# A change to a kernel

A Trainium2 kernel in raw Bass. Each change is traced through the code before it is run; then its result is given, and at the end why.

## The inputs

From the reference program:

~~~python
D_MODEL = 1024
BATCH = 1
SEQ = 512
DEPTH = 2
GRID_W = 64
CTX_LEN = 256
POOL_W = 256
POOL_WINDOWS = (2, 4, 8, 16)
POOL_GROUP = POOL_W // len(POOL_WINDOWS)
CONV_W = 256
CONV_K = 31
DIFF_W = 256
DIFF_HEADS = 4
DIFF_DH = DIFF_W // (2 * DIFF_HEADS)
NA_W = 256
NA_HEADS = 4
NA_DH = NA_W // NA_HEADS
NA_ROWS = 8
NA_COLS = 16
D_MIX = POOL_W + CONV_W + DIFF_W + NA_W
D_FF = 2816
N_MOD = 9
ROPE_BASE = 10000.0
EPS = 1e-6
LN_EPS = 1e-5
Q_BLOCK = 128
NEG_INF = -1e30
OFF_POOL = 0
OFF_CONV = OFF_POOL + POOL_W
OFF_DIFF = OFF_CONV + 2 * CONV_W
OFF_NA = OFF_DIFF + 3 * DIFF_W
D_IN = OFF_NA + 3 * NA_W
kernel_name = "hybrid_parallel_mixer_dit_block"
_drawn_inputs = setup_inputs
def setup_inputs(seed: int = 0) -> dict:
    key = jax.random.key(seed)
    ks = jax.random.split(key, 23)
    nrm = lambda k, shape, s: jax.random.normal(k, shape, jnp.float32) * s
    L, D = DEPTH, D_MODEL
    return {
        'x': nrm(ks[0], (BATCH, SEQ, D), 1.0),
        'c': nrm(ks[1], (BATCH, D), 1.0),
        'ctx': nrm(ks[2], (BATCH, CTX_LEN, D), 1.0),
        'c_ctx': nrm(ks[3], (D,), 1.0),
        'w_mod': nrm(ks[4], (L, D, N_MOD * D), 0.5 * D ** -0.5),
        'b_mod': nrm(ks[5], (L, N_MOD * D), 0.02),
        'g_norm': 1.0 + nrm(ks[6], (L, 3, D), 0.1),
        'ffn_in': nrm(ks[7], (L, 2, D, 2 * D_FF), D ** -0.5),
        'ffn_out': nrm(ks[8], (L, 2, D_FF, D), D_FF ** -0.5),
        'w_in': nrm(ks[9], (L, D, D_IN), D ** -0.5),
        'w_out': nrm(ks[10], (L, D_MIX, D), D_MIX ** -0.5),
        'pool_w': nrm(ks[11], (L, len(POOL_WINDOWS), POOL_GROUP, POOL_GROUP), POOL_GROUP ** -0.5),
        'pool_scale': 1.0 + nrm(ks[12], (L, POOL_W), 0.1),
        'conv_dw': nrm(ks[13], (L, CONV_K, CONV_W), CONV_K ** -0.5),
        'conv_dw_b': nrm(ks[14], (L, CONV_W), 0.02),
        'conv_ln_g': 1.0 + nrm(ks[15], (L, CONV_W), 0.1),
        'conv_ln_b': nrm(ks[16], (L, CONV_W), 0.02),
        'conv_pw': nrm(ks[17], (L, CONV_W, CONV_W), CONV_W ** -0.5),
        'conv_pw_b': nrm(ks[18], (L, CONV_W), 0.02),
        'diff_lambda': nrm(ks[19], (L, 4, DIFF_DH), 0.1),
        'diff_subln_g': 1.0 + nrm(ks[20], (L, 2 * DIFF_DH), 0.1),
        'na_rpb': nrm(ks[21], (L, NA_HEADS, 2 * NA_ROWS - 1, 2 * NA_COLS - 1), 0.1),
        'g_final': 1.0 + nrm(ks[22], (D,), 0.1),
    }
def setup_inputs(seed=0):
    import zlib
    import numpy as np
    out = dict(_drawn_inputs(seed))
    spreads = {}
    factors = {'pool_scale': 2.944,
     'conv_dw_b': 8.0,
     'conv_ln_g': 3.703,
     'conv_ln_b': 23.158,
     'conv_pw_b': 8.0,
     'diff_lambda': 5.851,
     'diff_subln_g': 3.66,
     'na_rpb': 45.157}
    for name, (base, spread) in spreads.items():
        noise = np.random.default_rng([zlib.crc32(name.encode()), seed]).standard_normal(out[name].shape)
        drawn = base * np.exp(spread * noise) if base else spread * noise
        out[name] = jnp.asarray(drawn.astype(out[name].dtype))
    for name, factor in factors.items():
        out[name] = (out[name] * factor).astype(out[name].dtype)
    return out
~~~

## The kernel

This version passes the check below. Parts that the changes do not touch are left out, as marked.

~~~python
import math
import numpy as np
import concourse.bass as bass
from concourse import mybir
F32 = mybir.dt.float32
F32R = mybir.dt.float32r
ALU = mybir.AluOpType
ACT = mybir.ActivationFunctionType
AX_X = mybir.AxisListType.X
P = 128
D = 1024
LAYERS = 2
LAT = 512
CTX = 256
TOK = LAT + CTX
DC = D // P
# ... lines 17 to 19 left out
N_MOD = 9
# ... lines 21 to 30 left out
DH = 64
DIFF_DH = 32
# ... lines 33 to 59 left out
        self.name, self.layer, self.half, self.group = name, layer, half, group
        self.pairs, self.kc, self.tokens, self.first = pairs, kc, tokens, first
        self.next_kc = 0
        self.after_norm = name == "mix_in" or name == "up" and group == 0
def plan_phases():
    out, unit = [], 0
    def add(name, layer, half, group, pairs, kc, tokens):
# ... lines 67 to 72 left out
    for layer in range(LAYERS):
        last = layer == LAYERS - 1
        for half in range(2):
# ... lines 76 to 83 left out
PHASES = plan_phases()
# ... lines 85 to 154 left out
class Tally:
    def __init__(self, engine, sems):
        self.engine, self.sems, self.n = engine, sems, {}
    def wait(self, name, more=1):
        self.n[name] = self.n.get(name, 0) + more
        self.engine.wait_ge(self.sems[name], self.n[name])
    def skip(self, name, more=1):
        self.n[name] = self.n.get(name, 0) + more
# ... lines 163 to 165 left out
def trunk(nc, xT, cond, w_mod, b_mod, gains, g_final, w_up, w_down, w_in, w_out, pool_w, conv_pw,
          conv_vec, conv_taps, lam_in, subln, rpb, consts, rope, pool_inv, masks, out):
    sems = {name: nc.alloc_semaphore(name) for name in SEMAPHORES}
    cursor = [((nc.sbuf_base + 31) // 32) * 32]
    def place(name, shape, dtype=F32, at=None):
        size = 4 * int(np.prod(shape[1:]))
        at = (at + 31) // 32 * 32 if at is not None else None
        if at is None:
            at = cursor[0]
            cursor[0] = at + (size + 31) // 32 * 32
        return nc.alloc_sbuf_tensor_at(name, shape, dtype, offset=at)
# ... lines 177 to 189 left out
    mod_vec = place("mod_vec", [P, 2, LAYERS * N_MOD * DC])
# ... lines 191 to 195 left out
    scale1 = place("scale1", [P, 2, DC])
    gates = place("gates", [P, 2, DC])
    eps_t = place("eps_t", [P, 2])
# ... lines 199 to 209 left out
    nmax = place("nmax", [P, 4])
    esum = place("esum", [P, 4])
# ... lines 212 to 224 stand in the diff
    pool_sb = place("pool_sb", [P, WC, P], at=at_ssq + 4 * WC * W)
    at_y = cursor[0]
    y_hi = place("y_hi", [P, DC, TOK], F32R)
    y_lo = place("y_lo", [P, DC, TOK], F32R)
# ... lines 229 to 235 left out
    first_rows = [place(f"first_rows{i}", [P, 2 * MOD_COLS], at=at_y + c * 4 * TOK) for i, c in enumerate((DC - 1, 2 * DC - 1))]
# ... lines 237 to 261 left out
    ps = nc.alloc_psum_tensor("ps", [P, 8 * 512], F32)
# ... lines 263 to 265 left out
    roots = [turn[:, 0:LAT // 4], turn[:, LAT // 4:LAT // 2]]
    spread = [turn[:, LAT:2 * LAT], turn[:, LAT // 2:LAT]]
# ... lines 268 to 275 left out
    def halves(tokens):
        return ((0, LAT, 0), (LAT, TOK, 1)) if tokens == TOK else ((0, LAT // 2, 0), (LAT // 2, LAT, 0))
# ... lines 278 to 295 left out
    def mod_chunk(layer, i):
        return (layer * N_MOD + i) * DC
# ... lines 298 to 313 left out
    with nc.Block() as block:
        @block.sync
        def _(sp):
# ... lines 317 to 328 left out
            def stack_heads(layer):
                scored = scores_before(layer)
                per_head = diff_scores(layer) // HEADS
                for h in range(HEADS):
# ... lines 333 to 343 left out
                    for s in range(2):
                        c = h // 2
                        rows = slice(DIFF_DH * ((2 * h + s) % 4), DIFF_DH * ((2 * h + s) % 4) + DIFF_DH)
# ... lines 347 to 388 left out
        def _(pool):
# ... lines 390 to 412 left out
            def mixer(layer, mods_before):
                pool.wait_ge(sems["mod_step"], MOD_STEPS * (mods_before - MOD_FIRST))
                pool.dma_start(rope_t[:, :, :], rope).then_inc(sems["rope_tables"], 16)
                pool.wait_ge(sems["norm_sum"], 2 * (2 + 3 * layer))
# ... lines 417 to 422 left out
                pool.wait_ge(sems["y_lo"], y_count(layer, 1))
# ... lines 424 to 426 left out
                def step(instruction):
# ... lines 428 to 431 left out
                for c, inv in enumerate((act_buf, hid_buf)):
# ... lines 433 to 440 left out
                    if c == 0:
                        step(pool.tensor_tensor(pool_a[DH:P, 1:n - 1], pool_b[DH:P, 0:n - 2], pool_b[DH:P, 2:n], ALU.add))
                        halves = (pool_b, pool_a)
                    else:
# ... lines 445 to 447 left out
                        halves = (pool_b, pool_a)
                    for g, buf in enumerate(halves):
                        rows = slice(DH * g, DH * g + DH)
# ... lines 451 to 461 left out
                def mask_band(h, row):
# ... lines 463 to 465 left out
                    pool.tensor_tensor(bands[h][:, :, :], bands[h][:, :, :], m,
                                       (ALU.mult, ALU.add)[row]).then_inc(sems[("band_step", "band_ready")[row]], 1)
# ... lines 468 to 473 left out
                def qk_low(n_split, c):
                    pool.wait_ge(sems["qk_hi"], 4 * layer + n_split + 1)
                    w = TOK if c >= WC or layer < LAYERS - 1 else LAT
                    pool.tensor_tensor(qk_lo[:, c, 0:w], z[:, DIFF_Q + c, 0:w], qk_hi[c][:, 0:w].bitcast(F32),
                                       ALU.subtract).then_inc(sems["qk_lo"], 1)
                pool.wait_ge(sems["rope_done"], layer + 1)
                load_band(HEADS - 1)
                for k, (kind, h, tiles, ctx, last) in enumerate(attention_steps(layer < LAYERS - 1)):
# ... lines 482 to 490 left out
                    e = (k % 2) * 2 + 1
                    t.wait("sums_inverted")
# ... lines 493 to 508 stand in the diff
            for n_phase, (p, (b0, n)) in enumerate(zip(PHASES, MOD_PLAN)):
                if p.name == "mix_in":
# ... lines 511 to 515 left out
                    with loop(pool, b0, b0 + n) as b:
                        fetch_mod(b)
                if p.name == "mix_out" or p.name == "down" and p.group == 1:
# ... lines 519 to 526 stand in the diff
            def split_hi(p, i, s, ahead):
                kc = ahead
                if not kc:
# ... lines 530 to 532 left out
                act.activation(w_hi[s][:, 0:kc, :], raw[s][:, 0:kc, :], ACT.Copy).then_inc(sems["split_hi"], 1)
            def square(src, s, tokens, wait_buffer):
                if wait_buffer is not None:
                    act.wait_ge(sems["sum_squares"], wait_buffer)
                act.activation(sq[s][:, 0:tokens], src, ACT.Square).then_inc(sems["square"], 1)
            def root(tokens, half):
# ... lines 539 to 567 stand in the diff
            def first_copy(j):
                t.wait("first_sum")
                if j >= 2:
                    act.wait_ge(sems["first_turn"], j - 1)
                act.activation(first_rows[j % 2][:, :], first_ps, ACT.Copy).then_inc(sems["first_rows"], 1)
            def first_y():
                (a0, b0, _), (a1, b1, _) = halves(TOK)
# ... lines 575 to 593 stand in the diff
            t.wait("const_rows", 3)
            t.wait("cond_silu")
            act.wait_ge(sems["first_pad"], 14)
            act.activation(cact_pad[:, :, 0:2], cact[:, :, :].rearrange("p t k -> p k t"), ACT.Copy).then_inc(sems["first_pad"], 1)
# ... lines 598 to 600 left out
            ssq_made[0] += DC - 1
            for s in range(2):
# ... lines 603 to 611 stand in the diff
                n = p.tokens
                h0 = hidden[0]
                pair0 = p.first // 2
                def body(i, ahead):
                    act.wait_ge(sems["unit_done"], 2 * i + (p.first + 1))
                    act.activation(like_unit(act_buf[:, 0:n], n, is_flat(p, i)), of_unit(0, n, is_flat(p, i)), ACT.Silu).then_inc(sems["slot_free0"], 1)
                    split_hi(p, i, 0, ahead)
                    split_hi(p, i, 1, ahead)
                    act.wait_ge(sems["slot_free1"], i + (pair0 + 1))
                    act.activation(h_hi[:, i, 0:n], hid_buf[:, 0:n], ACT.Copy).then_inc(sems["hidden_hi"], 1)
                act.wait_ge(sems["y_lo"], y_made[0])
                for a, b, _ in segments(p, mods):
                    if b - a == 1:
                        body(a, p.kc if b < p.pairs else p.next_kc)
# ... lines 626 to 629 left out
            def down(p, mods, squares):
                n = p.tokens
                pair0 = p.first // 2
                s0 = ssq_made[0]
                def body(i, ahead):
                    for s in range(2):
                        split_hi(p, i, s, ahead)
                        if squares:
                            act.wait_ge(sems[slot_free[s]], i + (pair0 + 1))
                            start = isinstance(i, int) and i == 0
                            square(x[:, 2 * i + s, 0:n], s, n, None if start else 2 * i + (s0 + s - 1))
                for a, b, _ in segments(p, mods):
# ... lines 642 to 645 left out
                    else:
                        with loop(act, a, b) as i:
                            body(i, p.kc)
            def down_last(p, norm):
                i, s0 = p.pairs - 1, ssq_made[0]
                (a0, b0, _), (a1, b1, _) = halves(p.tokens)
                for s in range(2):
                    t.wait("updated")
                    act.wait_ge(sems["sum_squares"], s0 + 2 * i + s - 1)
                    act.activation(sq[s][:, a0:b0], x[:, 2 * i + s, a0:b0], ACT.Square).then_inc(sems["square"], 1)
                root(p.tokens, 0)
                def second_square(s):
                    act.wait_ge(sems[slot_free[s]], p.first // 2 + i + 1)
                    act.activation(sq[s][:, a1:b1], x[:, 2 * i + s, a1:b1], ACT.Square).then_inc(sems["square"], 1)
                split_hi(p, i, 0, p.next_kc)
# ... lines 661 to 667 stand in the diff
                    if m < 2:
                        second_square(m)
# ... lines 670 to 679 stand in the diff
                def body(i, tokens, func, ahead):
                    for s in range(2):
# ... lines 682 to 685 left out
                for a, b, tokens in z_segments(p.layer):
                    func = ACT.Sigmoid if a == CONV_G // 2 else ACT.Copy
                    if b - a == 1:
                        body(a, tokens, func, p.kc if b < p.pairs else p.next_kc)
                    else:
                        with loop(act, a, b) as i:
                            body(i, tokens, func, p.kc)
            def mixer(layer):
# ... lines 694 to 697 left out
                def copy_values(k):
                    act.wait_ge(sems["v_turned"], layer * (TOK // P) + k + 1)
                    act.activation(v_sb[:, k, :], turn[:, 0:512], ACT.Copy).then_inc(sems["v_ready0"], 1)
                def qk_hi_part(c):
                    w = TOK if c >= WC else n
                    act.activation(qk_hi[c][:, 0:w], z[:, DIFF_Q + c, 0:w], ACT.Copy).then_inc(sems["qk_hi"], 1)
                def conv_squares():
                    act.wait_ge(sems["pool_d"], WC * (layer + 1))
                    for c in range(WC):
                        t.wait("conv_cent")
                        act.activation((act_buf, hid_buf)[c][:, 0:n], sq[c][:, 0:n], ACT.Square).then_inc(sems["conv_sq"], 1)
                def conv_root_and_pool():
                    t.wait("conv_var")
                    act.activation(rquad[:, 0:n // 4], outs[:, 0:n // 4], ACT.Sqrt, bias=eps_t[:, 1:2], scale=1.0 / W).then_inc(sems["conv_sqrt"], 1)
                    for c in range(WC):
                        t.wait("pool_mm")
                        act.activation(z[:, POOL_U + c, 0:n], (turn, outs)[c][:, 0:n], ACT.Identity,
                                       scale=cvecs[:, layer, 4, c:c + 1]).then_inc(sems["pool_out"], 1)
                def conv_silu():
                    for c in range(WC):
                        t.wait("conv_norm")
                        act.activation(sq[c][:, 0:n], sq[c][:, 0:n], ACT.Silu, bias=cvecs[:, layer, 2, c:c + 1],
                                       scale=cvecs[:, layer, 1, c:c + 1]).then_inc(sems["conv_act"], 1)
                def conv_bias(c):
                    t.wait("conv_pw")
                    act.activation(z[:, 2 * c, 0:n], outs[:, 0:n], ACT.Identity,
                                   bias=cvecs[:, layer, 3, c:c + 1]).then_inc(sems["conv_out"], 1)
# ... lines 725 to 739 left out
                def exponentials(k, s):
                    kind, h, tiles, ctx, _ = steps[k]
# ... lines 742 to 816 left out
                    act.activation(y_hi[:, m, 0:n], mixed[m][:, 0:n], ACT.Copy).then_inc(sems["y_hi"], 1)
# ... lines 818 to 832 left out
        def _(dve):
            t = Tally(dve, sems)
            y_made, ssq_made, squares_made, hidden = [0], [0], [0], [0]
            def split_lo(p, i, s, ahead):
                kc = ahead
# ... lines 838 to 858 left out
            def mod_quarters(b):
                dve.wait_ge(sems["mod_turned"], b - (MOD_FIRST - 1))
                dve.tensor_reduce(mod_quads[:, :], mod_turn[:, :, :].rearrange("p t (n q) -> p (t n) q", q=QUAD), AX_X,
                                  ALU.add).then_inc(sems["mod_quads"], 1)
            def mod_finish(b):
                dve.wait_ge(sems["mod_sum"], b - (MOD_FIRST - 1))
                dve.tensor_tensor(mod_diag[:, :, :], mod_ps.rearrange("p (n a) -> p n a", a=P // QUAD),
                                  quad_of[:, :].rearrange("p (n a) -> p n a", n=1).to_broadcast([P, 4, P // QUAD]),
                                  ALU.mult).then_inc(sems["mod_diagonal"], 1)
                dve.wait_ge(sems["mod_diagonal"], 2 * b - (2 * MOD_FIRST - 1))
                dve.tensor_reduce(mod_out[:, :], mod_diag[:, :, :], AX_X, ALU.add).then_inc(sems["mod_diagonal"], 1)
                dve.wait_ge(sems["mod_diagonal"], 2 * b - (2 * MOD_FIRST - 2))
                dve.tensor_tensor(mod_vec[:, :, bass.ds(2 * b, 2)], mod_out[:, :].rearrange("p (t c) -> p t c", t=2),
                                  mod_bias[:, :, bass.ds(2 * b, 2)].to_broadcast([P, 2, 2]),
                                  ALU.add).then_inc(sems["mod_vec"], 1)
            def add_squares(m_first, s, tokens, made):
                if m_first:
                    dve.tensor_copy(ssq[:, 0:tokens], sq[s][:, 0:tokens]).then_inc(sems["sum_squares"], 1)
                else:
                    dve.wait_ge(sems["sum_squares"], made)
                    dve.tensor_tensor(ssq[:, 0:tokens], ssq[:, 0:tokens], sq[s][:, 0:tokens], ALU.add).then_inc(sems["sum_squares"], 1)
            def invert_root(tokens, half):
# ... lines 881 to 887 stand in the diff
                mods_ready(layer, 3 * norm + 1)
                a = mod_chunk(layer, 3 * norm + 1)
                for tok in range(2):
# ... lines 891 to 919 stand in the diff
                pair0 = p.first // 2
                h0 = hidden[0]
                def body(i, ahead, with_mod):
# ... lines 923 to 928 left out
                    dve.wait_ge(sems["slot_free0"], i + (pair0 + 1))
                    if h0 or not isinstance(i, int) or i:
                        dve.wait_ge(sems["hidden_lo"], i + h0)
                    else:
                        dve.wait_ge(sems["y_lo"], y_made[0])
                    flat = is_flat(p, i)
                    dve.tensor_tensor(like_unit(hid_buf[:, 0:n], n, flat), like_unit(act_buf[:, 0:n], n, flat), of_unit(1, n, flat),
                                      ALU.mult).then_inc(sems["slot_free1"], 1)
                    split_lo(p, i, 1, ahead)
                    dve.wait_ge(sems["hidden_hi"], i + (h0 + 1))
                    dve.tensor_tensor(h_lo[:, i, 0:n], hid_buf[:, 0:n], h_hi[:, i, 0:n].bitcast(F32), ALU.subtract).then_inc(sems["hidden_lo"], 1)
# ... lines 940 to 971 left out
                            dve.wait_ge(sems["square"], 2 * i + (q0 + s + 1))
# ... lines 973 to 983 left out
            def final_half(half):
                a, b, _ = halves(LAT)[half]
# ... lines 986 to 989 left out
            def down_last(p, b0, mods, norm):
# ... lines 991 to 1002 left out
                def add_square(half):
                    lo, hi, _ = parts[half]
                    dve.wait_ge(sems["square"], q0 + 2 * i + 1 + 2 * half)
                    dve.wait_ge(sems["sum_squares"], s0 + 2 * i + half)
                    dve.tensor_tensor(ssq[:, lo:hi], ssq[:, lo:hi], sq[0][:, lo:hi], ALU.add).then_inc(sems["sum_squares"], 1)
# ... lines 1008 to 1021 left out
                if norm is None:
# ... lines 1023 to 1027 left out
                def after(m):
                    if m == 0:
                        second_update(0)
                        split_lo(p, i, 0, p.next_kc)
                    if m == 1:
                        second_update(1)
                    if m == 2:
# ... lines 1035 to 1043 stand in the diff
                taps = [0]
                with_ctx = layer < LAYERS - 1
                conv_out = CONV_OUT if with_ctx else LAT
                def convolve(n):
                    for _ in range(n):
# ... lines 1049 to 1053 left out
                        if k == 0:
                            ins = dve.tensor_scalar(conv_acc[c][:, 0:conv_out], src, w, cvecs[:, layer, 0, c:c + 1], ALU.mult, ALU.add)
# ... lines 1056 to 1060 left out
                def rope(chunk, table):
                    half = DIFF_DH // 4
                    part = z[:, chunk, 0:LAT]
                    dve.stream_shuffle(sq[0][:, 0:LAT], part, [d ^ half for d in range(DIFF_DH)]).then_inc(sems["rope_step"], 1)
                    dve.tensor_tensor(sq[1][:, 0:LAT], part, rope_t[:, table, :], ALU.mult).then_inc(sems["rope_step"], 1)
                    t.wait("rope_step", 2)
                    dve.tensor_tensor(sq[0][:, 0:LAT], sq[0][:, 0:LAT], rope_t[:, table + 1, :], ALU.mult).then_inc(sems["rope_step"], 1)
                    t.wait("rope_step")
                    dve.tensor_tensor(part, sq[1][:, 0:LAT], sq[0][:, 0:LAT], ALU.add).then_inc(sems["rope_step"], 1)
# ... lines 1070 to 1113 left out
            def mixer(layer):
# ... lines 1115 to 1142 left out
                spread = value_jobs(with_ctx)[-2][-1]
                def maxima(k, s):
                    kind, h, tiles, ctx, _ = steps[k]
# ... lines 1146 to 1164 left out
                def scale_probs(k):
                    kind, h, tiles, ctx, _ = steps[k]
# ... lines 1167 to 1208 left out
                for m in MIX_ORDER:
# ... lines 1210 to 1213 left out
                    t.wait("y_hi")
                    dve.tensor_tensor(y_lo[:, m, 0:n], mixed[m][:, 0:n], y_hi[:, m, 0:n].bitcast(F32), ALU.subtract).then_inc(sems["y_lo"], 1)
                y_made[0] += DC
            t.wait("cond_silu")
            def first_split(s):
                dve.wait_ge(sems["split_hi"], s + 1)
                dve.tensor_tensor(w_lo[s][:, 0:DC, :], raw[s][:, 0:DC, :], w_hi[s][:, 0:DC, :].bitcast(F32), ALU.subtract).then_inc(sems["split_lo"], 1)
            def first_mods(j):
                t.wait("first_turn")
                part = slice(2 * j, 2 * j + 2)
                for tok in range(2):
                    dve.tensor_tensor(mod_vec[:, tok, 0:2 * DC].rearrange("p (w m) -> p w m", w=2)[:, :, part], first_out[j][:, :, :, tok],
                                      mod_bias[:, 0, 0:2 * DC].rearrange("p (w m) -> p w m", w=2)[:, :, part],
                                      ALU.add).then_inc(sems["mod_vec"], 1)
                dve.wait_ge(sems["mod_vec"], 2 * j + 2)
                for tok in range(2):
                    ins = dve.scalar_tensor_tensor(scale1[:, tok, part], mod_vec[:, tok, DC + 2 * j:DC + 2 * j + 2], 1.0,
                                                   gain[:, 0, part], ALU.add, ALU.mult)
                ins.then_inc(sems["first_scale"], 1)
            def first_y():
                (a0, b0, _), (a1, b1, _) = halves(TOK)
                for m in range(DC + 1):
# ... lines 1236 to 1259 stand in the diff
                dve.wait_ge(sems["square"], m + 1)
                add_squares(m == 0, m % 2, TOK, m)
# ... lines 1262 to 1269 left out
            dve.tensor_reduce(quad_of[:, :], blocks, AX_X, ALU.add).then_inc(sems["quadsum"], 1)
            dve.tensor_reduce(mod_turn[:, 0, 0:QUAD], ident[:, :].rearrange("p (a q) -> p q a", q=QUAD), AX_X,
                              ALU.add).then_inc(sems["quadsum"], 1)
# ... lines 1273 to 1290 left out
        def _(pe):
            t = Tally(pe, sems)
            y_made, hidden, ssq_made, squares_made = [0], [0], [0], [0]
# ... lines 1294 to 1304 left out
            def norm_reduce(tokens, half):
                a, b, _ = halves(tokens)[half]
                q = (b - a) // 4
                for src, last in ((ssq, False), (sq[1], True)):
                    pe.wait_ge(sems["square" if last else "sum_squares"], (squares_made if last else ssq_made)[0])
                    for g in range(4):
                        mm = pe.matmul(roots[half][32 * g:32 * g + 32, 0:q], ones[:, 0:32], src[:, a + q * g:a + q * g + q],
                                       start=not last, stop=last)
                mm.then_inc(sems["norm_sum"], 1)
            def norm_spread(tokens, half):
                a, b, _ = halves(tokens)[half]
                q = (b - a) // 4
# ... lines 1317 to 1323 stand in the diff
                    pe.wait_ge(sems[f"mod_first{b}"], 16)
                if j:
                    pe.wait_ge(sems["first_rows"], j)
                else:
                    pe.wait_ge(sems["first_pad"], 15)
                for k in range(DC):
                    g = k % 4
# ... lines 1331 to 1336 stand in the diff
                        at = MOD_COLS * w + P * c
                        mm = pe.matmul(first_out[j][:, w, c, :], first_rows[j % 2][:, at:at + P], kind_of[:, :], start=True, stop=True)
                mm.then_inc(sems["first_turn"], 1)
            def run_last(p, b0, with_mod, rhs_hi, rhs_lo):
                i = p.pairs - 1
                (a0, c0, _), (a1, c1, _) = halves(p.tokens)
                for s in range(2):
                    pe.wait_ge(sems["split_lo"], 2 * i + p.first + s + 1)
                    pe.wait_ge(sems[slot_free[s]], p.first // 2 + i)
                    for k in range(p.kc):
                        mm = product(s, k, p.kc, rhs_hi, rhs_lo, [(a0, c0, 0)])
# ... lines 1348 to 1350 left out
                for s in range(2):
                    for k in range(p.kc):
                        if s == 0 and k == p.kc // 3:
# ... lines 1354 to 1360 stand in the diff
                ssq_made[0] += 1
                squares_made[0] += 2
            def run(p, b0, mods, rhs_hi, rhs_lo, ready, made):
                pair0 = p.first // 2
                def body(i, first, with_mod, tokens):
                    def unit_ready(s):
                        pe.wait_ge(sems["split_lo"], 2 * i + (p.first + s + 1))
                        if pair0 or not first:
                            pe.wait_ge(sems[slot_free[s]], i + pair0)
                    if first and p is PHASES[0]:
                        for k in range(p.kc):
                            pe.wait_ge(sems[ready], made + 2 * k + 2)
                            for s in range(2):
                                if k == 0:
                                    unit_ready(s)
# ... lines 1376 to 1383 stand in the diff
                        for half, (a, b, _) in enumerate(parts):
# ... lines 1385 to 1391 stand in the diff
                                        if k == 0 and half == 0:
                                            unit_ready(s)
                                        if s == 0:
                                            pe.wait_ge(sems[ready], made + half * DC + k + 1)
                                        mm = product(s, k, p.kc, rhs_hi, rhs_lo, [(a, b, a)])
                                        if k == p.kc - 1 and half == len(parts) - 1:
                                            mm.then_inc(sems["unit_done"], 1)
                        pe.wait_ge(sems[ready], made + 2 * DC)
                    elif first and p.name == "mix_out":
                        t.wait("head_sq")
                        for s, lo, hi in ((0, 0, 2), (None, 0, 0), (0, 2, 4), (1, 0, 4), (0, 4, 7), (1, 4, 7), (0, 7, 8), (1, 7, 8)):
                            if s is None:
                                for a, b in spans(tokens):
                                    mm = pe.matmul(turn[:, a:b], pairsum[:, :], act_buf[:, a:b], start=True, stop=True)
# ... lines 1406 to 1438 left out
            def mixer(layer):
# ... lines 1440 to 1474 left out
                def conv_spread():
# ... lines 1476 to 1478 left out
                    for g in range(4):
                        row, rows = (pick[:, g - 1, :], P) if g else (ones[0:1, :], 1)
# ... lines 1481 to 1495 left out
                def scores(k, s):
                    kind, h, tiles, ctx, _ = steps[k]
# ... lines 1498 to 1505 left out
                    else:
                        rows = slice(DH * (h % 2), DH * (h % 2) + DH)
# ... lines 1508 to 1542 left out
                def head_values(h, part, i, n_iter):
                    rows = slice(DH * (h % 2), DH * (h % 2) + DH)
# ... lines 1545 to 1558 left out
                def transpose_probs(k, s):
                    kind, h, tiles, ctx, _ = steps[k]
# ... lines 1561 to 1606 left out
                t.skip("head_out")
                t.skip("exp", 2)
                pe.wait_ge(sems["exp"], t.n["exp"])
            t.wait("cond_silu")
            t.wait("const_rows", 3)
            ssq_made[0] += DC - 1
# ... lines 1613 to 1622 stand in the diff
                    if p.name != "up" or p.group == 0:
                        made = y_made[0] - (DC if p.name == "mix_out" else 2 * DC)
                    run(p, b0 - p.after_norm, mods, y_hi, y_lo, "y_lo", made)
                    if p.name == "mix_in":
                        mixer(p.layer)
                        y_made[0] += DC
                    if p.name == "mix_out":
                        y_made[0] += 2 * DC
# ... lines 1631 to 1641 left out
def _weight_units(w, groups=1):
    rows, cols = w.shape
    return w.reshape(groups, rows // groups // P, P, cols // P, P).transpose(0, 3, 2, 1, 4)
def _constants():
# ... lines 1646 to 1656 left out
    scale = np.float32(DIFF_DH ** -0.5)
# ... lines 1658 to 1670 left out
def _layout(x, c, ctx, c_ctx, w_mod, b_mod, g_norm, ffn_in, ffn_out, w_in, w_out, pool_w, pool_scale,
            conv_dw, conv_dw_b, conv_ln_g, conv_ln_b, conv_pw, conv_pw_b, diff_lambda, diff_subln_g,
            na_rpb, g_final):
    tokens = np.concatenate([x[0], ctx[0]], 0)
# ... lines 1675 to 1678 left out
    bias = _feature_major(b_mod.reshape(-1))
# ... lines 1680 to 1711 left out
~~~

## The check

Each version is built for the chip and then run in the instruction-level simulator with its race detector on. The run must end, and the outputs must be finite and agree with the reference within bounds. A version can fail by a data race, a semaphore race, a deadlock, NaN or inf, wrong values, a read of memory that it has not written, or a refusal by the build. The simulator fills memory that was never written with NaN and refuses most reads of bytes that still belong to an earlier tile.

## Change 1, to the kernel above

~~~diff
--- before.py
+++ after.py
@@ -212,13 +212,16 @@
     rsum = place("rsum", [P, 4])
     nrsum = place("nrsum", [P, 4])
     pick = place("pick", [P, 3, P])
+    warm = place("warm", [P, 1])
     act_buf = place("act_buf", [P, TOK])
     hid_buf = place("hid_buf", [P, TOK])
     at_sq = cursor[0]
     sq = [place(f"sq{s}", [P, TOK]) for s in range(2)]
+    normed = [sq[0], act_buf, sq[1], hid_buf]
     at_rstd = cursor[0]
     rstd = place("rstd", [P, POOL_LEN])
     rquad = rstd[:, 0:TOK // 4]
+    rquads = [rstd[:, 0:LAT // 4], rstd[:, LAT // 4:LAT // 2]]
     at_ssq = cursor[0]
     ssq = place("ssq", [P, TOK])
     pw_sb = place("pw_sb", [P, WC, W], at=at_ssq)
@@ -493,16 +496,6 @@
                     factor = nrsum[:, e - 1:e] if kind == "diff" else rsum[:, e:e + 1]
                     factor = factor.to_broadcast([P, keys.stop - keys.start])
                     pool.tensor_tensor(e_sb[:, e, keys], e_sb[:, e, keys], factor, ALU.mult).then_inc(sems["half_scaled"], 1)
-            def normalize(tokens):
-                a, b, _ = halves(tokens)[1]
-                norms[0] += 1
-                pool.wait_ge(sems["rstd_copied"], norms[0])
-                for m in range(DC):
-                    if m >= 2:
-                        pool.wait_ge(sems["affine"], 2 * DC * (norms[0] - 1) + DC + m - 1 if norms[0] > 1 else 2 * m - 2)
-                    pool.tensor_tensor(sq[m % 2][:, a:b], x[:, m, a:b], rstd[:, a:b], ALU.mult).then_inc(sems["normed1"], 1)
-            norms = [0]
-            normalize(TOK)
             pool.wait_ge(sems[f"mod_first{MOD_FIRST - 1}"], 16)
             fetch_mod(MOD_FIRST, wait=False)
             fetched = MOD_FIRST + 1
@@ -519,8 +512,6 @@
                     if n_phase + 1 < len(PHASES) and MOD_PLAN[n_phase + 1][1]:
                         fetch_mod(MOD_PLAN[n_phase + 1][0])
                         fetched = MOD_PLAN[n_phase + 1][0] + 1
-                    if n_phase + 1 < len(PHASES):
-                        normalize(p.tokens)
         @block.scalar
         def _(act):
             t = Tally(act, sems)
@@ -539,29 +530,27 @@
                 a, b, _ = halves(tokens)[half]
                 q = (b - a) // 4
                 t.wait("norm_sum")
-                act.activation(rquad[:, 0:q], roots[half][:, 0:q], ACT.Sqrt, bias=eps_t[:, 0:1], scale=1.0 / D).then_inc(sems["norm_sqrt"], 1)
-            def copy_spread(tokens):
-                a, b, _ = halves(tokens)[1]
-                t.wait("spread1")
-                act.activation(rstd[:, a:b], spread[1][:, 0:b - a], ACT.Copy).then_inc(sems["rstd_copied"], 1)
+                act.activation(rquads[half][:, 0:q], roots[half][:, 0:q], ACT.Sqrt, bias=eps_t[:, 0:1], scale=1.0 / D).then_inc(sems["norm_sqrt"], 1)
             def make_y(layer, norm, tokens, after=None):
                 t.wait("scale_ready")
                 shift = mod_chunk(layer, 3 * norm)
-                for half, (a, b, k) in enumerate(halves(tokens)):
-                    for m in range(DC):
-                        buf = (act_buf, hid_buf)[m % 2]
-                        t.wait(f"normed{half}")
-                        if m >= 2:
-                            act.wait_ge(sems["y_lo"], y_made[0] + half * DC + m - 1)
-                        act.activation(buf[:, a:b], sq[m % 2][:, a:b], ACT.Identity,
-                                       bias=mod_vec[:, k, shift + m:shift + m + 1],
-                                       scale=scale1[:, k, m:m + 1]).then_inc(sems["affine"], 1)
-                        t.wait("affine")
-                        if half == 0:
-                            act.activation(y_hi[:, m, a:b], buf[:, a:b], ACT.Copy).then_inc(sems["y_hi"], 1)
-                            if after:
-                                after(m)
+                a, b, k = halves(tokens)[0]
+                for m in range(DC):
+                    t.wait("normed0")
+                    act.activation(y_hi[:, m, a:b], normed[m % 4][:, a:b], ACT.Identity,
+                                   bias=mod_vec[:, k, shift + m:shift + m + 1]).then_inc(sems["y_hi"], 1)
+                    if after:
+                        after(m)
+                a, b, k = halves(tokens)[1]
+                for m in range(DC):
+                    t.wait("normed1")
+                    act.activation(y_hi[:, m, a:b], normed[m % 4][:, a:b], ACT.Identity,
+                                   bias=mod_vec[:, k, shift + m:shift + m + 1]).then_inc(sems["y_hi"], 1)
+                if norm != 1:
+                    load_silu()
                 y_made[0] += 2 * DC
+            def load_silu():
+                act.activation(warm[:, :], eps_t[:, 0:1], ACT.Silu)
             y_made = [0]
             ssq_made = [0]
             hidden = [0]
@@ -575,19 +564,14 @@
                 for m in range(DC):
                     buf = (act_buf, hid_buf)[m % 2]
                     if m % 2 == 0:
-                        first_copy(m // 2)
                         t.wait("first_scale")
                     t.wait("normed0")
-                    if m >= 2:
-                        act.wait_ge(sems["y_lo"], 2 * m - 2)
-                    act.activation(buf[:, a0:b0], sq[m % 2][:, a0:b0], ACT.Identity, bias=mod_vec[:, 0, m:m + 1],
-                                   scale=scale1[:, 0, m:m + 1]).then_inc(sems["affine"], 1)
-                    t.wait("affine")
-                    act.activation(y_hi[:, m, a0:b0], buf[:, a0:b0], ACT.Copy).then_inc(sems["y_hi"], 1)
+                    act.activation(y_hi[:, m, a0:b0], normed[m % 4][:, a0:b0], ACT.Identity, bias=mod_vec[:, 0, m:m + 1]).then_inc(sems["y_hi"], 1)
+                    if m % 2 == 0 and m < DC - 2:
+                        first_copy(m // 2 + 1)
                     t.wait("normed1")
-                    act.activation(buf[:, a1:b1], sq[m % 2][:, a1:b1], ACT.Identity, bias=mod_vec[:, 1, m:m + 1],
-                                   scale=scale1[:, 1, m:m + 1]).then_inc(sems["affine"], 1)
-                    t.skip("affine")
+                    act.activation(y_hi[:, m, a1:b1], normed[m % 4][:, a1:b1], ACT.Identity, bias=mod_vec[:, 1, m:m + 1]).then_inc(sems["first_hi"], 1)
+                load_silu()
                 y_made[0] += 2 * DC
             t.wait("cond", 16)
             act.activation(cact[:, :, :], cvec[:, :, :], ACT.Silu).then_inc(sems["cond_silu"], 1)
@@ -603,9 +587,8 @@
                 act.wait_ge(sems[raw_loaded[s]], 16)
                 act.activation(w_hi[s][:, 0:DC, :], raw[s][:, 0:DC, :], ACT.Copy).then_inc(sems["split_hi"], 1)
             root(TOK, 0)
-            t.wait("spread0")
+            first_copy(0)
             root(TOK, 1)
-            copy_spread(TOK)
             first_y()
             t.wait("inputs", 16 * 9)
             def up(p, mods):
@@ -661,7 +644,6 @@
                 if norm is None:
                     second_square(0)
                     second_square(1)
-                    t.wait("spread0")
                     root(p.tokens, 1)
                     return
                 def after(m):
@@ -670,10 +652,7 @@
                     if m == 2:
                         split_hi(p, i, 1, p.next_kc)
                     if m == 3:
-                        t.wait("spread0")
                         root(p.tokens, 1)
-                    if m == 6:
-                        copy_spread(p.tokens)
                 make_y(*norm, p.tokens, after)
                 ssq_made[0] += DC
             def mix_in(p):
@@ -881,7 +860,7 @@
                 a, b, _ = halves(tokens)[half]
                 q = (b - a) // 4
                 t.wait("norm_sqrt")
-                dve.reciprocal(rquad[:, 0:q], rquad[:, 0:q]).then_inc(sems["rstd"], 1)
+                dve.reciprocal(rquads[half][:, 0:q], rquads[half][:, 0:q]).then_inc(sems["rstd"], 1)
             def mods_ready(layer, i):
                 dve.wait_ge(sems["mod_vec"], (mod_chunk(layer, i) + DC) // 2)
             def make_scale(layer, norm):
@@ -891,29 +870,34 @@
                     ins = dve.scalar_tensor_tensor(scale1[:, tok, :], mod_vec[:, tok, a:a + DC], 1.0,
                                                    gain[:, 3 * layer + norm, :], ALU.add, ALU.mult)
                 ins.then_inc(sems["scale_ready"], 1)
-            def make_y(tokens, after=None):
-                (a0, b0, _), (a1, b1, _) = halves(tokens)
+            def make_y(layer, norm, tokens, after=None):
+                (a0, b0, k0), (a1, b1, k1) = halves(tokens)
+                shift = mod_chunk(layer, 3 * norm)
+                t.wait("scale_ready")
                 t.wait("spread0")
                 for m in range(DC + 1):
                     if m < DC:
-                        if m >= 2:
-                            t.wait("affine")
-                        dve.tensor_tensor(sq[m % 2][:, a0:b0], x[:, m, a0:b0], spread[0][:, 0:b0 - a0], ALU.mult).then_inc(sems["normed0"], 1)
+                        if m >= 4:
+                            dve.wait_ge(sems["y_lo"], y_made[0] + m - 3)
+                        dve.scalar_tensor_tensor(normed[m % 4][:, a0:b0], x[:, m, a0:b0], scale1[:, k0, m:m + 1], spread[0][:, 0:b0 - a0],
+                                                 ALU.mult, ALU.mult).then_inc(sems["normed0"], 1)
                     if m:
                         t.wait("y_hi")
-                        buf = (act_buf, hid_buf)[(m - 1) % 2]
-                        dve.tensor_tensor(y_lo[:, m - 1, a0:b0], buf[:, a0:b0], y_hi[:, m - 1, a0:b0].bitcast(F32),
-                                          ALU.subtract).then_inc(sems["y_lo"], 1)
+                        dve.scalar_tensor_tensor(y_lo[:, m - 1, a0:b0], normed[(m - 1) % 4][:, a0:b0], mod_vec[:, k0, shift + m - 1:shift + m],
+                                                 y_hi[:, m - 1, a0:b0].bitcast(F32), ALU.add, ALU.subtract).then_inc(sems["y_lo"], 1)
                     if after:
                         after(m)
-                t.skip("affine", 2)
-                for m in range(DC):
-                    t.wait("affine")
-                    buf = (act_buf, hid_buf)[m % 2]
-                    dve.tensor_copy(y_hi[:, m, a1:b1], buf[:, a1:b1]).then_inc(sems["y_hi"], 1)
-                    t.wait("y_hi")
-                    dve.tensor_tensor(y_lo[:, m, a1:b1], buf[:, a1:b1], y_hi[:, m, a1:b1].bitcast(F32),
-                                      ALU.subtract).then_inc(sems["y_lo"], 1)
+                t.wait("spread1")
+                for m in range(DC + 1):
+                    if m < DC:
+                        if m >= 4:
+                            dve.wait_ge(sems["y_lo"], y_made[0] + DC + m - 3)
+                        dve.scalar_tensor_tensor(normed[m % 4][:, a1:b1], x[:, m, a1:b1], scale1[:, k1, m:m + 1], spread[1][:, 0:b1 - a1],
+                                                 ALU.mult, ALU.mult).then_inc(sems["normed1"], 1)
+                    if m:
+                        t.wait("y_hi")
+                        dve.scalar_tensor_tensor(y_lo[:, m - 1, a1:b1], normed[(m - 1) % 4][:, a1:b1], mod_vec[:, k1, shift + m - 1:shift + m],
+                                                 y_hi[:, m - 1, a1:b1].bitcast(F32), ALU.add, ALU.subtract).then_inc(sems["y_lo"], 1)
                 y_made[0] += 2 * DC
             def up(p, b0, mods):
                 n = p.tokens
@@ -1035,9 +1019,9 @@
                         add_square(1)
                     if m == 3:
                         split_lo(p, i, 1, p.next_kc)
-                    if m == 5:
+                    if m == 4:
                         invert_root(p.tokens, 1)
-                make_y(p.tokens, after)
+                make_y(*norm, p.tokens, after)
             def mix_in(p):
                 layer = p.layer
                 t.n["zeros"] = layer
@@ -1236,24 +1220,26 @@
                     if m < DC:
                         if m % 2 == 0:
                             first_mods(m // 2)
-                        if m >= 2:
-                            dve.wait_ge(sems["affine"], 2 * m - 3)
                         if m == 0:
                             t.wait("spread0")
-                        dve.tensor_tensor(sq[m % 2][:, a0:b0], x[:, m, a0:b0], spread[0][:, 0:b0 - a0], ALU.mult).then_inc(sems["normed0"], 1)
+                            t.wait("spread1")
+                        if m % 2 == 0:
+                            dve.wait_ge(sems["first_scale"], m // 2 + 1)
+                        if m >= 4:
+                            dve.wait_ge(sems["y_lo"], 2 * m - 6)
+                        dve.scalar_tensor_tensor(normed[m % 4][:, a0:b0], x[:, m, a0:b0], scale1[:, 0, m:m + 1], spread[0][:, 0:b0 - a0],
+                                                 ALU.mult, ALU.mult).then_inc(sems["normed0"], 1)
+                        dve.scalar_tensor_tensor(normed[m % 4][:, a1:b1], x[:, m, a1:b1], scale1[:, 1, m:m + 1], spread[1][:, 0:b1 - a1],
+                                                 ALU.mult, ALU.mult).then_inc(sems["normed1"], 1)
                     if m == 0:
                         first_split(1)
                     if m:
                         t.wait("y_hi")
-                        buf = (act_buf, hid_buf)[(m - 1) % 2]
-                        dve.tensor_tensor(y_lo[:, m - 1, a0:b0], buf[:, a0:b0], y_hi[:, m - 1, a0:b0].bitcast(F32),
-                                          ALU.subtract).then_inc(sems["y_lo"], 1)
-                        dve.wait_ge(sems["affine"], 2 * m)
-                        dve.tensor_copy(y_hi[:, m - 1, a1:b1], buf[:, a1:b1]).then_inc(sems["first_hi"], 1)
+                        dve.scalar_tensor_tensor(y_lo[:, m - 1, a0:b0], normed[(m - 1) % 4][:, a0:b0], mod_vec[:, 0, m - 1:m],
+                                                 y_hi[:, m - 1, a0:b0].bitcast(F32), ALU.add, ALU.subtract).then_inc(sems["y_lo"], 1)
                         t.wait("first_hi")
-                        dve.tensor_tensor(y_lo[:, m - 1, a1:b1], buf[:, a1:b1], y_hi[:, m - 1, a1:b1].bitcast(F32),
-                                          ALU.subtract).then_inc(sems["y_lo"], 1)
-                t.skip("affine", 2 * DC)
+                        dve.scalar_tensor_tensor(y_lo[:, m - 1, a1:b1], normed[(m - 1) % 4][:, a1:b1], mod_vec[:, 1, m - 1:m],
+                                                 y_hi[:, m - 1, a1:b1].bitcast(F32), ALU.add, ALU.subtract).then_inc(sems["y_lo"], 1)
                 y_made[0] += 2 * DC
             t.wait("first_in", 32)
             for m in range(DC - 1):
@@ -1317,7 +1303,7 @@
                 t.wait("rstd")
                 for g in range(4):
                     row, rows = (pick[:, g - 1, :], P) if g else (ones[0:1, :], 1)
-                    mm = pe.matmul(spread[half][:, q * g:q * g + q], row, rquad[0:rows, 0:q], start=True, stop=True)
+                    mm = pe.matmul(spread[half][:, q * g:q * g + q], row, rquads[half][0:rows, 0:q], start=True, stop=True)
                 mm.then_inc(sems[f"spread{half}"], 1)
             def first_mods(j):
                 for b in (j, MOD_FIRST // 2 + j):
@@ -1331,6 +1317,7 @@
                     mm = pe.matmul(first_ps[QUAD * g:QUAD * g + QUAD, :], cact_pad[:, k, :], mod_start[:, j::MOD_FIRST // 2, k, :],
                                    start=(k < 4), stop=(k >= 4))
                 mm.then_inc(sems["first_sum"], 1)
+            def first_turn(j):
                 pe.wait_ge(sems["first_rows"], j + 1)
                 for w in range(2):
                     for c in range(MOD_COLS // P):
@@ -1354,7 +1341,7 @@
                             ssq_made[0] += DC - 1
                             squares_made[0] += DC
                             norm_reduce(p.tokens, 0)
-                        if s == 1 and k == 0:
+                        if s == 0 and k == p.kc // 3 + 5:
                             norm_spread(p.tokens, 0)
                         mm = product(s, k, p.kc, rhs_hi, rhs_lo, [(a1, c1, LAT)])
                     mm.then_inc(sems["unit_done"], 1)
@@ -1376,8 +1363,10 @@
                                 mm = product(s, k, p.kc, rhs_hi, rhs_lo, even_spans(tokens))
                                 if k == p.kc - 1:
                                     mm.then_inc(sems["unit_done"], 1)
-                            if k % 2 == 0 and k < DC - 2:
-                                first_mods(1 + k // 2)
+                            if k in (1, 3):
+                                first_mods(2 + k // 2)
+                            if k in (2, 4):
+                                first_turn(1 + k // 2)
                         t.wait("inputs", 16 * 9)
                     elif first and p.after_norm:
                         parts = [h for h in halves(p.tokens) if h[1] <= tokens]
@@ -1385,7 +1374,7 @@
                             for step in range(LAG[half] + p.kc):
                                 if half == 0 and step == 3 and pair0:
                                     norm_reduce(p.tokens, 1)
-                                if half == 0 and step == 6 and pair0:
+                                if half == 0 and step == 5 and pair0:
                                     norm_spread(p.tokens, 1)
                                 for s, k in ((0, step), (1, step - LAG[half])):
                                     if 0 <= k < p.kc:
@@ -1613,10 +1602,14 @@
             squares_made[0] += DC
             pe.wait_ge(sems["pick"], 4)
             norm_reduce(TOK, 0)
+            first_mods(0)
+            t.wait("norm_sqrt")
+            norm_reduce(TOK, 1)
             norm_spread(TOK, 0)
-            norm_reduce(TOK, 1)
+            first_turn(0)
             norm_spread(TOK, 1)
-            first_mods(0)
+            first_mods(1)
+            first_turn(1)
             y_made[0] += 2 * DC
             for p, (b0, mods) in zip(PHASES, MOD_PLAN):
                 if p.name in ("up", "mix_in", "mix_out"):
~~~

### Trace

1. The diff in order.
 - Placement: `warm` [P,1], list `normed` over `sq[0]`, `act_buf`, `sq[1]`, `hid_buf`; `rquads` are two 128-column parts of `rstd`.
 - Pool: `normalize` and its calls go.
 - ACT: `root` uses `rquads`; `copy_spread` and the `affine` increments go; `y_hi` comes straight from `normed`; `load_silu` is new; `first_copy` is reordered.
 - DVE: both normalisation halves now run here, with `scale1` and `mod_vec` as pointer scalars and `spread[0]`/`spread[1]` read from PSUM.
 - PE: `norm_spread` moves earlier in `run_last` and `run`; `first_mods` is split into `first_mods` and `first_turn`; the start is reordered.

2. Do the counts still agree? In `make_y` DVE raises `normed0` 8 times and `normed1` 8 times, and ACT waits once for each. ACT raises `y_hi` 16 times and DVE waits 16 times. `y_lo` rises 8 + 8. At the start `y_hi` and `first_hi` rise 8 each, each waited 8 times, and `y_lo` rises two per m, 16. `y_made += 2 * DC` matches everywhere. The printed `affine`, `rstd_copied` and ACT `spread0`/`spread1` waits all leave with their producers. Counts agree.

3. Is a `normed` slot overwritten while still read? At m = 4 slot 0 held m = 0. DVE waits `y_lo >= y_made + 1`, the y_lo of m = 0, which itself waited ACT's `y_hi`. At m = 7 the wait is +4, for m = 3. The second half adds DC and uses disjoint columns. In `first_y`, m = 4 waits `2*4-6 = 2`, both halves of m = 0; m = 7 waits 8, all of m = 3. Both readers are covered.

4. Are the borrowed buffers free at the first write? `sq[1]` is read by PE in `norm_reduce`; that half's `spread` follows `norm_sum`, `norm_sqrt` and `rstd`, so the read is over. `second_square` writes columns a1:b1 while half 0 writes a0:b0. `add_square(1)` reads `sq[0]` on DVE before half 1. `act_buf` was last read in `mix_out` by the `pairsum` matmul, earlier on PE than `norm_reduce`, and matmuls complete in order. `hid_buf` was read by ACT before `hidden_hi`, which DVE awaited. Afterwards ACT's `up` waits `y_lo` for `y_made`, and Pool's mixer waits `y_count(layer, 1)`. Free on both sides.

5. PSUM banks of `turn`, taken as starting on a bank boundary (its placement is left out): roots at columns 0:128 and 128:256 and `spread[1]` at 256:512 share one bank; `spread[0]` at 512:1024 is the next. DVE reads `spread[0]` during half 0 while PE's `norm_reduce(1)` and ACT's `root(1)` use the other bank. `norm_spread(1)` follows `rstd`, hence ACT's read. DVE's reads of `spread[1]` follow `spread1`, and PE waits for `made + 2 * DC` before leaving the first unit. At the start `norm_reduce(TOK, 1)` would meet ACT reading `roots[0]`; `t.wait("norm_sqrt")` stands before it. The PSUM page's bank rule holds here.

6. Does the start deadlock? PE: reduce 0, `first_mods(0)`, reduce 1, spread 0, `first_turn(0)`, spread 1, `first_mods(1)`, `first_turn(1)`. ACT: root 0, copy 0, root 1. `first_turn(0)` needs copy 0, which needs `first_sum` 1, already raised. `first_turn(1)` needs copy 1, which follows y_hi of m = 0; that needs DVE's `first_mods(0)` with `first_turn` 1, `spread0` and `spread1`, all earlier on PE. The printed code leaves DVE's two `invert_root` calls out; the old PE order put both spreads before `first_mods(0)`, so both inversions must precede `first_y`.

7. Middle trips. PE k = 1 waits `y_lo` 4 (m = 1), then `first_mods(2)` raises `first_sum` 3. ACT m = 2 copies j = 2 and proceeds. k = 2 waits `y_lo` 6 (m = 2), then `first_turn(2)`. DVE m = 4 needs `first_turn` 3, given. k = 3 waits 8, which DVE makes in m = 4, then `first_mods(3)`; ACT m = 4 copies j = 3; k = 4 waits 10, then `first_turn(3)`; DVE m = 6 needs `first_turn` 4. The chain closes.

8. `first_rows` overlay the bytes of `y_hi[:, 7]` and `y_lo[:, 7]`. ACT writes `y_hi` m = 7 after `first_scale` 4 at m = 6, which follows `first_turn` 4. The overwrite is ordered after PE's reads. `first_copy(2)` waits `first_turn` 1 before reusing buffer 0.

9. `first_ps` and `first_out` are placed in lines left out. Could `first_mods(1)` writing `first_ps` collide with DVE reading `first_out[0]`? The two-chunk `part` per block gives MOD_COLS = 256, so `first_ps` is 512 fp32 columns, a whole bank, and `first_out` must sit elsewhere. A spread sharing a bank with either stays unseen.

10. `run_last`: `kc//3 + 5` is 7 for kc = 8, and 8 for kc = 11, so `norm_spread(0)` does occur. Half 0 of `y_hi` may then be written while PE still reads y in `mix_out`; those products use `[(a1, c1, LAT)]`, the other columns, and the half-0 products precede. Next phase: step 3 reduces, ACT `after(3)` roots, DVE `after(4)` inverts before y_lo of m = 4, and step 5 spreads only after step 4 saw that y_lo. DVE's `after(4)` needs only PE step 3, which needs y_lo of m = 2. No cycle.

11. New operands. `scalar_tensor_tensor` takes one PSUM tensor at most, plus SBUF scalars [P,1]; legal by the PSUM page. `scale1` is awaited through `scale_ready` or `first_scale` on DVE itself. `mod_vec` of the shift chunk lies below the count `mods_ready` awaited. Value: y_hi rounds `normed + shift`, and y_lo subtracts it from the same sum; algebra is unchanged. `warm` is written only, from `eps_t`, already used as bias by `root`; 32 bytes more.

12. Pool loses the delay of `normalize(TOK)` before `fetch_mod(MOD_FIRST, wait=False)`. Could its target overlap `mod_start`, still read by PE? The target is left out. The old last wait, `affine` 12, covered only m up to 5 and not PE's reads for j = 3, so it was no full guard of that buffer. The early blocks remain open. The mixer keeps its own waits: `mod_step`, `norm_sum` 2*(2+3*layer) and `y_lo`.

13. No fault appears in the printed lines. The riskiest new access is DVE's long read of `spread[1]` beside PE; `pe.wait_ge(sems[ready], made + 2 * DC)` closes it. The remaining risk is Pool's earlier fetch and unseen PSUM placement, which would give a data race. The forecast is a pass.

Verdict before the run: it passes the check (chance of passing: 79 in 100).

### Result

The version passed the check.

## Why change 1 passed

A near version failed with a data race:

~~~text
PsumBankConflict: PSUM bank conflict (core 0): Activation READ(ps) and the earlier PE WRITE(ps) both use PSUM bank 4, partitions 0-31, and nothing orders them: the earlier instruction is PE instruction #13 and engine Activation is only synchronized with PE instructions through #8.
Prior Instruction I-8249 :  PE Matmult wait:S[square]>=8 out=[dt.float32@ps_set+2176:[[4096, 32], [1, 64]]] in=[dt.float32@sq1_92_set+512:[[768, 128], [1, 64]], dt.float32@ones_r_73_set:[[128, 128], [1, 32]]] start_tensor_calc=False stop_tensor_calc=True tile_size=(128, 32) tile_position=(0, 0) 
[cut]
~~~

From that version to this one (the hunks that bear on the fault; 9 others are left out):

~~~diff
--- before.py
+++ after.py
@@ -588,4 +588,5 @@
                 act.activation(w_hi[s][:, 0:DC, :], raw[s][:, 0:DC, :], ACT.Copy).then_inc(sems["split_hi"], 1)
             root(TOK, 0)
+            first_copy(0)
             root(TOK, 1)
             first_y()
@@ -1596,9 +1603,10 @@
             pe.wait_ge(sems["pick"], 4)
             norm_reduce(TOK, 0)
+            first_mods(0)
+            t.wait("norm_sqrt")
             norm_reduce(TOK, 1)
-            first_mods(0)
             norm_spread(TOK, 0)
+            first_turn(0)
             norm_spread(TOK, 1)
-            first_turn(0)
             first_mods(1)
             first_turn(1)
~~~

The easiest break is the start of PE, where the half-1 reduction now runs close to ACT's `root(TOK, 0)`. `roots` are the first two 128-column parts of `turn`, so both halves share a bank. `t.wait("norm_sqrt")` before `norm_reduce(TOK, 1)` holds PE until ACT has read `roots[0]`.

The near version issues `norm_reduce(TOK, 1)` straight after half 0. The message's prior instruction, I-8249, waits `S[square]>=8`, reads `sq1` from column 512 (half 1) and writes `ps` at column 2176, which is 2048 + 128: `roots[1]` in bank 4. ACT's reader is not named; it is likely the Sqrt of `root(TOK, 0)`, since ACT's other start-up reads, `root(TOK, 1)` and `first_copy(0)`, wait on this or later PE work. In the kernel before the change, `norm_spread(TOK, 0)` stood between the reductions and its `t.wait("rstd")` gave the order.

The rule comes from the message and the PSUM page: two engines on one bank and the same partitions need an order, even at different columns.

In later phases that begin after a norm, `norm_reduce(p.tokens, 1)` comes at step 3, after `y_lo` values that already depend on the first root; PE's order for the final norm is not printed.

The trace in hindsight. The forecast was right. Step 5 decided it: it put both roots and `spread[1]` in one bank and named `t.wait("norm_sqrt")` as the guard. The message confirms its assumption that `turn` starts on a bank boundary, at column 2048.

Step 2 slips once: ACT's `spread0` and `spread1` waits go, but their producers do not, since PE's `norm_spread` still raises both and DVE waits for them. The counts still agree.

Step 13 ranks DVE's read of `spread[1]` as riskiest, while the near run shows the start-up reduction. Step 6 infers the left-out `invert_root` calls from the old order, step 9 leaves the placement of `first_ps` and `first_out` open, and step 12 leaves Pool's fetch target open. The pass shows no race from these in the simulator and settles nothing about the chip.

To carry over. When matmuls are reordered so that one writes PSUM earlier, list every other engine's read or write of that bank, other columns included, and find the wait that orders it. A wait inside a call moved out from between two others may have been the only guard.
